# A change to a kernel

A Trainium2 kernel in raw Bass. Each change is traced through the code before it is run; then its result is given, and at the end why.

## The inputs

From the reference program:

~~~python
D_MODEL = 1024
BATCH = 1
SEQ = 256
DEPTH = 4
DEC_BATCH = 8
DEC_SEQ = 1
PAST_LEN = 256
PAGE_SIZE = 128
N_MIXERS = 3
EPS = 1e-6
NEG = -1e30
TINY = 1e-30
D_FF = 2816
CONV_W = 3
HEAD_DIM = 64
NSA_HEADS = 16
NSA_GROUPS = 4
NSA_HPG = NSA_HEADS // NSA_GROUPS
CMP_BLOCK = 32
SEL_BLOCK = 64
CMP_PER_SEL = SEL_BLOCK // CMP_BLOCK
N_SEL = 8
WINDOW = 512
NSA_QB = 64
FORCE_SCORE = 1e4
NSA_QW = NSA_HEADS * HEAD_DIM
NSA_KVW = NSA_GROUPS * 6 * HEAD_DIM
NSA_IN = NSA_QW + NSA_KVW + NSA_HEADS * 3
DIFF_HEADS = 8
DIFF_KV_HEADS = 4
DIFF_REP = DIFF_HEADS // DIFF_KV_HEADS
DIFF_QW = DIFF_HEADS * 2 * HEAD_DIM
DIFF_IN = DIFF_QW + DIFF_KV_HEADS * 4 * HEAD_DIM
DIFF_QB = 128
N_CONV = (DEPTH + 2) // 3
N_NSA = (DEPTH + 1) // 3
N_DIFF = DEPTH // 3
kernel_name = 'hybrid_conv_nsa_diffattn_decoder_step'
_drawn_inputs = setup_inputs
def setup_inputs(seed: int = 0) -> dict:
    key = jax.random.key(seed)
    ks = jax.random.split(key, 24)
    f32 = jnp.float32
    def nrm(k, shape, scale):
        return jax.random.normal(k, shape, f32) * scale
    n_pages = PAST_LEN // PAGE_SIZE
    n_used = DEC_BATCH * n_pages
    n_phys = n_used + (n_used + 3) // 4
    w_buf = min(WINDOW, PAST_LEN)
    page_table = jax.random.permutation(ks[6], n_phys)[:n_used].reshape(DEC_BATCH, n_pages).astype(jnp.int32)
    return {
        'x_prompt': nrm(ks[0], (BATCH, SEQ, D_MODEL), 1.0),
        'x_sample': nrm(ks[1], (DEC_BATCH, DEC_SEQ, D_MODEL), 1.0),
        'state_conv': nrm(ks[2], (N_CONV, DEC_BATCH, CONV_W - 1, D_MODEL), 1.0),
        'cache_nsa': nrm(ks[3], (N_NSA, n_phys, PAGE_SIZE, NSA_GROUPS, 4 * HEAD_DIM), 1.0),
        'state_nsa_win': nrm(ks[4], (N_NSA, DEC_BATCH, w_buf, NSA_GROUPS, 2 * HEAD_DIM), 1.0),
        'cache_diff': nrm(ks[5], (N_DIFF, n_phys, PAGE_SIZE, DIFF_KV_HEADS, 4 * HEAD_DIM), 1.0),
        'page_table': page_table,
        'norm_g': 1.0 + nrm(ks[7], (DEPTH, 6, D_MODEL), 0.02),
        'ffn_w_in': nrm(ks[8], (DEPTH, 2, D_MODEL, 2 * D_FF), D_MODEL ** -0.5),
        'ffn_w_out': nrm(ks[9], (DEPTH, 2, D_FF, D_MODEL), D_FF ** -0.5),
        'conv_w_in': nrm(ks[10], (N_CONV, D_MODEL, 3 * D_MODEL), D_MODEL ** -0.5),
        'conv_w': nrm(ks[11], (N_CONV, CONV_W, D_MODEL), CONV_W ** -0.5),
        'conv_w_out': nrm(ks[12], (N_CONV, D_MODEL, D_MODEL), D_MODEL ** -0.5),
        'nsa_w_in': nrm(ks[13], (N_NSA, D_MODEL, NSA_IN), D_MODEL ** -0.5),
        'nsa_w_cmp': nrm(ks[14], (N_NSA, 2, CMP_BLOCK, HEAD_DIM), CMP_BLOCK ** -0.5),
        'nsa_w_out': nrm(ks[15], (N_NSA, NSA_QW, D_MODEL), NSA_QW ** -0.5),
        'diff_w_in': nrm(ks[16], (N_DIFF, D_MODEL, DIFF_IN), D_MODEL ** -0.5),
        'diff_lambda': nrm(ks[17], (N_DIFF, 4, HEAD_DIM), 0.1),
        'diff_subln_g': 1.0 + nrm(ks[18], (N_DIFF, 2 * HEAD_DIM), 0.02),
        'diff_w_out': nrm(ks[19], (N_DIFF, DIFF_QW, D_MODEL), DIFF_QW ** -0.5),
    }
def setup_inputs(seed=0):
    import zlib
    import numpy as np
    out = dict(_drawn_inputs(seed))
    spreads = {}
    factors = {}
    for name, (base, spread) in spreads.items():
        noise = np.random.default_rng([zlib.crc32(name.encode()), seed]).standard_normal(out[name].shape)
        drawn = base * np.exp(spread * noise) if base else spread * noise
        out[name] = __import__('jax').numpy.asarray(drawn.astype(out[name].dtype))
    for name, factor in factors.items():
        out[name] = (out[name] * factor).astype(out[name].dtype)
    return out
~~~

## The kernel

This version passes the check below. Parts that the changes do not touch are left out, as marked.

~~~python
import math
from contextlib import ExitStack
import concourse.bass as bass
from concourse import mybir
F32 = mybir.dt.float32
F32R = mybir.dt.float32r
BF16 = mybir.dt.bfloat16
I32 = mybir.dt.int32
ALU = mybir.AluOpType
ACT = mybir.ActivationFunctionType
AX_X = mybir.AxisListType.X
P = 128
D_MODEL = 1024
SEQ = 256
DEC = 8
T = SEQ + DEC
DEPTH = 4
# ... lines 18 to 20 left out
HEAD = 64
GROUPS = 4
CMP_BLOCK = 32
N_CMP = SEQ // CMP_BLOCK
# ... lines 25 to 27 left out
NC = D_MODEL // P
NF = D_FF // P
HC = 4
GT = 4
GC = GT * P
RING = 4
# ... lines 34 to 39 left out
TOK = [(0, P), (P, P), (SEQ, DEC)]
def lam_init(layer):
    return 0.8 - 0.6 * math.exp(-0.3 * layer)
class Group:
    def __init__(self, kind, n, unit0, units, sub, index, tiles=GT):
        self.kind, self.n, self.unit0, self.units, self.sub, self.index, self.tiles = \
# ... lines 46 to 51 left out
    subs, unit, index, attends, convs, hlow = [], 0, 0, 0, 0, 0
# ... lines 53 to 88 left out
def trunk_kernel(nc, x_prompt, x_sample, state_conv, cache_nsa, state_nsa_win, cache_diff, page_table,
# ... lines 90 to 93 left out
    subs, stage_order = make_plan()
    stage_of = {item: n for n, item in enumerate(stage_order)}
    n_norm = DEPTH * 6 * NC
    n_convw = 2 * 3 * NC
    gain_rows = n_norm + n_convw + 1
    cols_b = gain_rows - P
    ctx = ExitStack()
    with ctx:
        base = (nc.sbuf_base + 31) // 32 * 32
        cursor = [base]
        def place(name, shape, dt=F32, at=None):
            size = (math.prod(shape[1:]) * (2 if dt == BF16 else 4) + 31) // 32 * 32
            if at is None:
                at = cursor[0]
                cursor[0] += size
            return nc.alloc_sbuf_tensor_at(name, shape, dt, offset=at)
        def sem(name):
            return ctx.enter_context(nc.semaphore(name))
# ... lines 112 to 126 left out
        arena = cursor[0]
# ... lines 128 to 134 left out
        ident = place("ident", [P, P])
# ... lines 136 to 138 left out
        gains = place("gains", [P, gain_rows])
        conv_state = place("conv_state", [P, NC, 32])
        cmp_w = place("cmp_w", [P, CMP_BLOCK])
        cmp_w_tok = place("cmp_w_tok", [P, P])
        cmp_ok = place("cmp_ok", [P, 2, N_CMP])
        cmp_bias = place("cmp_bias", [P, 2, N_CMP])
# ... lines 145 to 153 left out
        minus_half = place("minus_half", [P, 32])
        pages = place("pages", [1, 16], I32)
        conv_tok = place("conv_tok", [18, D_MODEL], at=cursor[0])
        kv_sample = place("kv_sample", [DEC, NSA_KVW])
        small = place("small", [P, 288])
# ... lines 159 to 161 left out
        gates = small[:, 0:144].rearrange("p (t c) -> p t c", t=3)
        gate_rows = small[:, 144:147]
        lam = small[:, 147:148]
        neg_lam = small[:, 148:149]
# ... lines 166 to 171 stand in the diff
        sub_v, sub_r = small[:, 16:32], small[:, 0:16]
        mx, nmx, esum, coef = (small[:, 176 + 16 * k:192 + 16 * k].rearrange("p (b c) -> p b c", b=4)
                               for k in range(4))
        tok_in = place("tok_in", [P, 3, D_MODEL], at=arena)
        gain_a = place("gain_a", [P, P], at=arena + 12288)
        gain_b = place("gain_b", [cols_b, P], at=arena + 12800)
        state_tok = place("state_tok", [32, D_MODEL], at=arena + 13312)
        cmp_tok = place("cmp_tok", [CMP_BLOCK, P], at=arena + 17408)
        lam_in = place("lam_in", [P, 4, HEAD], at=arena + 17920)
# ... lines 181 to 185 left out
        q_t = place("q_t", [P, NC, T], at=y_at)
        o_tok = place("o_tok", [P, 2, D_MODEL], at=sq_at)
        z_prompt = place("z_prompt", [P, NC, SEQ], at=sq_at)
        k_odd = place("k_odd", [P, GROUPS, 2, SEQ], at=tmp_at)
        kv_t = place("kv_t", [P, NSA_KVT, T], at=arena)
        kv_tok = place("kv_tok", [P, 2, NSA_KVW], at=arena + 12672)
        probs = place("probs", [P, 2, 4, SEQ], at=arena + 24960)
# ... lines 193 to 199 stand in the diff
        cmp_s = place("cmp_s", [P, 2, 16, N_CMP], at=arena + 33152)
        cmp_e = place("cmp_e", [P, 2, 16, N_CMP], at=arena + 34176)
        cmp_m = place("cmp_m", [P, 2, 16], at=arena + 35200)
        cmp_pt = place("cmp_pt", [P, 2, P], at=arena + 36224)
# ... lines 204 to 221 left out
        ps = ctx.enter_context(nc.psum_tensor("ps", [P, 8, 512], F32))
# ... lines 223 to 227 left out
        x_updated = sem("x_updated")
# ... lines 229 to 246 left out
        post_added = sem("post_added")
        y_scaled = sem("y_scaled")
        conv_step = sem("conv_step")
# ... lines 250 to 255 stand in the diff
        pool_step = sem("pool_step")
        init_turned = sem("init_turned")
        init_copied = sem("init_copied")
        x_turned = sem("x_turned")
        lam_exp = sem("lam_exp")
# ... lines 261 to 320 left out
        dve_const = sem("dve_const")
        lam_summed = sem("lam_summed")
# ... lines 323 to 389 left out
        for s in subs:
# ... lines 391 to 394 left out
            if s.kind == "diff":
                a, b = value_home(s)
                homes["diff"] = [place("v_diff_a", [P, 4, 2, GROUPS, P], at=a),
                                 place("v_diff_b", [P, 4, 2, GROUPS, P], at=b)]
        @block.gpsimd
# ... lines 400 to 405 stand in the diff
            fill(tmp[:, 0, 0:256], 0.0)
            fill(tmp[:, 1, 0:256], 0.0)
            fill(tmp[:, 2, 0:32], 0.0)
            fill(mean_col[:, 0:1], 1.0 / D_MODEL)
# ... lines 410 to 415 left out
            pool.wait_ge(pool_step, n[0])
            def select(t, pattern, op, fill, base, mult):
                nc.gpsimd.affine_select(out=t, in_=t, compare_op=op, fill=fill, base=base,
                                        pattern=pattern, channel_multiplier=mult).then_inc(pool_step, 1)
                n[0] += 1
# ... lines 421 to 427 stand in the diff
            copy(causal[:, :], tmp[:, 0, 0:P])
            select(cmp_ok[:, :, :], [[P, 2], [-CMP_BLOCK, N_CMP]], ALU.is_ge, 0.0, -(CMP_BLOCK - 1), 1)
            nc.gpsimd.tensor_scalar(cmp_bias[:, :, :], cmp_ok[:, :, :], -1.0, -NEG, ALU.add, ALU.mult)\
# ... lines 431 to 444 left out
            for norm in range(2 * len(subs)):
                s = subs[norm // 2]
                if norm % 2 == 0:
                    for c in range(1, NC):
# ... lines 449 to 451 left out
                        nc.gpsimd.tensor_tensor(sum_pre[:, :], sum_pre[:, :] if c > 1 else sq[:, 0, :], sq[:, c, :],
                                                ALU.add).then_inc(pre_summed, 1)
                if s.kind == "nsa" and norm % 2:
                    for b in range(s.cache_units):
# ... lines 456 to 461 left out
                        if b < DEC:
                            page = wstage[:, t % RING, :, :].rearrange("p (t g) (h c) -> p t (g h) c", t=2, c=256)
                            keys = page[:, :, :, 128:192]
                        else:
                            keys = wstage[:, t % RING, 0:2, :].rearrange("p t (g c) -> p t g c", g=GROUPS)[:, :, :, 0:HEAD]
                        nc.gpsimd.tensor_copy(k_pairs[:, b % 2, :, :, :], keys).then_inc(keys_paired, 1)
# ... lines 468 to 474 left out
                if s.kind == "diff" and norm % 2:
                    pool.wait_ge(sub_var, 1)
                    nc.gpsimd.tensor_tensor(sub_r, sub_v, minus_half[:, 0:16], ALU.pow).then_inc(sub_rs, 1)
# ... lines 478 to 481 left out
                nc.gpsimd.tensor_tensor(rs[:, :], var[:, :], minus_half[:, 0:3], ALU.pow).then_inc(rs_ready, 1)
# ... lines 483 to 488 left out
        def _(act):
            split = [0]
            def split_to(upto):
                while split[0] < upto:
                    u = split[0]
                    t = stage_of["w", u]
                    act.wait_ge(loaded[t % RING], 32 * (t // RING + 1))
                    if u >= RING:
                        act.wait_ge(unit_used, u - RING + 1)
                    n, cols = unit_shape[u]
                    nc.scalar.activation(w_high_ring[:, u % RING, 0:n, 0:cols], wstage[:, t % RING, 0:n, 0:cols],
                                         ACT.Copy).then_inc(w_high, 1)
                    split[0] += 1
            def ffn_drain(gate, piece, chunk):
                act.wait_ge(gate_scaled, gate)
# ... lines 504 to 511 stand in the diff
            def attend(s):
# ... lines 513 to 518 stand in the diff
                    nc.scalar.activation(gates[0:DEC, 2, :], g_ps[0:DEC, 2, :], ACT.Tanh, scale=0.5)\
                        .then_inc(gates_tanh, 1)
                act.wait_ge(conv_stored, 16 * stores["conv_stored"])
                for n, (tt, j) in enumerate(BATCHES[kind]):
                    rows_n = TOK[tt][1]
                    dst = kv_tok[:, tt, 512 * j:512 * j + 512] if tt < 2 else kv_sample[:, 512 * j:512 * j + 512]
                    act.wait_ge(tok_turned, b0 + n + 1)
                    nc.scalar.activation(dst, ps[0:rows_n, n % 6, :], ACT.Copy).then_inc(tok_copied, 1)
# ... lines 527 to 539 left out
                if kind == "nsa":
# ... lines 541 to 545 left out
                    nc.scalar.activation(cmp_e[:, :, :, :], cmp_s[:, :, :, :], ACT.Exp, scale=SCALE).then_inc(cmp_exp, 1)
# ... lines 547 to 553 left out
                def keep_values(b):
# ... lines 555 to 558 left out
                    if kind == "diff":
                        dst, src = homes["diff"][b // 4][:, b % 4, :, :, :], page[:, :, :, 128:256]
                    elif b < DEC:
                        dst, src = homes["sel"][:, b, :, :, :], page[:, :, :, 192:256]
# ... lines 563 to 565 left out
                    nc.scalar.activation(dst, src, ACT.Copy).then_inc(cache_kept, 1)
# ... lines 567 to 571 left out
                for n in range(len(tasks) + 1):
                    if kind == "nsa" and n == DEC:
                        copy_scores(0)
                    if n < len(tasks):
                        m, keys = n0 + n, P * (tasks[n][0] + 1)
# ... lines 577 to 612 left out
                else:
                    act.wait_ge(z_turned, 1)
                    z = ps[:, 0:4, :].rearrange("p a (b t) -> p (a b) t", b=2)
# ... lines 616 to 627 stand in the diff
                    split_to(s.ins[0].end + 2)
                    ffn_drain(gates0 + 1, pieces0 + 1, slice(0, 2))
                    u0 = split[0]
# ... lines 631 to 685 left out
        def _(dve):
            V = nc.vector
            split = [0]
            def low_part(u, n, cols):
                V.tensor_tensor(w_low_ring[:, u % RING, 0:n, 0:cols],
                                wstage[:, stage_of["w", u] % RING, 0:n, 0:cols],
                                w_high_ring[:, u % RING, 0:n, 0:cols].bitcast(F32), ALU.subtract).then_inc(w_low, 1)
            def split_to(upto):
                while split[0] < upto:
                    u = split[0]
                    dve.wait_ge(w_high, u + 1)
                    low_part(u, *unit_shape[u])
                    split[0] += 1
            steps = {}
            def chain(ins, signal):
                steps[signal.name] = steps.get(signal.name, 0) + 1
                ins.then_inc(signal, 1)
                dve.wait_ge(signal, steps[signal.name])
# ... lines 704 to 719 left out
            def norm_var(norm):
                dve.wait_ge(stats_done, norm + 1)
                b = norm_bank(norm)
                V.tensor_scalar(var[:, 0:2], ps[:, b, 0:2], EPS, None, ALU.add).then_inc(var_ready, 1)
                V.tensor_scalar(var[0:DEC, 2:3], ps[0:DEC, b, 2:3], EPS, None, ALU.add).then_inc(var_ready, 1)
            def norm_copy(s):
                dve.wait_ge(bcast_done, 2 * s.i + 1)
                V.tensor_copy(r_pre[:, :], ps[:, norm_bank(2 * s.i), 8:8 + T]).then_inc(rstd_ready, 1)
                dve.wait_ge(rstd_ready, s.i + 1)
            def low_x(s, c):
                dve.wait_ge(x_updated, NC * s.i + c + 1)
                dve.wait_ge(x_high, NC * s.i + c + 1)
# ... lines 732 to 769 stand in the diff
            def conv_filter(s, c):
                for dst, taps in ((y[:, c, 0:SEQ], [u_prompt[:, c, j:j + SEQ] for j in range(3)]),
                                  (y[:, c, SEQ:T], [u_sample[:, c, j, :] for j in range(3)])):
                    chain(V.tensor_scalar(dst, taps[0], conv_tap(s, 0, c), None, ALU.mult), conv_step)
# ... lines 774 to 776 left out
            def drain(s, g):
                dve.wait_ge(unit_used, g.end)
                if g.kind in ("q", "kv"):
                    dst = (q_t if g.kind == "q" else kv_t)
# ... lines 781 to 785 left out
                elif g.kind == "conv_cv":
# ... lines 787 to 794 left out
                    dve.wait_ge(psum_drained, g.index + 1)
# ... lines 796 to 808 left out
                elif g.kind == "conv_b":
# ... lines 810 to 813 left out
                    dve.wait_ge(psum_drained, g.index + 1)
# ... lines 815 to 818 left out
            def attend(s):
                kind = s.kind
                n0, tasks = task0[kind], TASKS[kind]
                def step(ins):
                    chain(ins, att_step)
                def decode_queries():
                    src = q_t[:, :, SEQ:T]
                    dst = q_dec[:, :].rearrange("p (b c k) -> p c b k", b=DEC, k=2)
                    if kind == "diff":
                        step(V.memset(q_dec[:, :], 0.0))
                        step(V.tensor_copy(dst[0:64, :, :, 0], src[0:64]))
                        V.tensor_copy(dst[64:128, :, :, 1], src[64:128]).then_inc(dec_q, 1)
                    else:
                        step(V.memset(q_pair[:, :], 0.0))
                        step(V.tensor_copy(dst[0:64, :, :, 0], src[0:64]))
                        step(V.tensor_copy(dst[0:64, :, :, 1], src[64:128]))
                        by_pair = lambda t: t.rearrange("p (j e h) -> p j e h", e=2, h=4)
# ... lines 836 to 841 stand in the diff
                    step(V.tensor_tensor(cmp_prod[:, :, :, :],
                                         groups_t[:, :, 0, 0:SEQ].rearrange("p g (n l) -> p g n l", l=CMP_BLOCK),
# ... lines 844 to 850 stand in the diff
                    V.tensor_copy(k_odd[64:128, :, 1, :], groups_t[0:64, :, 2, 0:SEQ]).then_inc(keys_odd, 1)
                    dve.wait_ge(gates_tanh, 2)
                    for t, n in ((slice(0, 2), P), (slice(2, 3), DEC)):
                        V.tensor_scalar(gates[0:n, t, :], gates[0:n, t, :], 0.5, 0.5, ALU.mult, ALU.add)\
                            .then_inc(gates_ready, 1)
                    dve.wait_ge(cmp_turned, 1)
                    V.tensor_tensor(vc_diag[:, :, :], ps[:, 6, 0:HEAD].unsqueeze(1).broadcast_to([P, 16, HEAD]),
# ... lines 858 to 868 stand in the diff
                        .then_inc(cmp_shifted, 1)
                    dve.wait_ge(cmp_exp, 1)
                    step(V.tensor_tensor(cmp_e[:, :, :, :], cmp_e[:, :, :, :],
# ... lines 872 to 879 left out
                def task_max(n):
                    m, keys = n0 + n, P * (tasks[n][0] + 1)
# ... lines 882 to 887 left out
                def task_mix(n):
                    m, (qt, br, g) = n0 + n, tasks[n]
                    keys = P * (qt + 1)
# ... lines 891 to 901 left out
                    else:
                        step(V.tensor_scalar(cf[:, 2:4], cf[:, 2:4], lam, -1.0, ALU.mult, ALU.mult))
                        step(mix())
                        V.tensor_tensor(maps[:, 0:2, :], maps[:, 0:2, :], maps[:, 2:4, :], ALU.add).then_inc(at_mixed, 1)
                def task_add(n):
                    m, (qt, br, g) = n0 + n, tasks[n]
                    dve.wait_ge(at_pv, m + 1)
                    if kind == "diff":
                        V.tensor_copy(o_tok[:, qt, 256 * g:256 * g + 256], ps[:, 6, 0:256]).then_inc(at_scaled, 1)
# ... lines 911 to 1003 left out
                else:
# ... lines 1005 to 1019 left out
                    V.tensor_scalar(s_mx[0][0:64, :], ps[0:64, 6, 0:1], EPS, None, ALU.add).then_inc(sub_var, 1)
# ... lines 1021 to 1025 left out
            for s in subs:
# ... lines 1027 to 1031 left out
                if s.kind == "ffn":
                    gates0, pieces0, g1 = s.ffn * (NF // 2), s.h_before, s.ins[1]
                    ffn_drain(s.ins[0].set, s.ins[0].end, s.ins[0].index, gates0, pieces0, slice(0, 2))
                    u0 = split[0]
                    with dve.Fori(0, (NF // 2 - 1) // 2) as i:
                        for k in range(2):
# ... lines 1038 to 1041 left out
                            ffn_drain(s.ins[1 + k].set, i * 4 + s.ins[1 + k].end, i * 2 + (g1.index + k), i * 2 + (gates0 + 1 + k),
# ... lines 1043 to 1053 left out
                V.tensor_reduce(sum_post[:, :], sq[:, 0:GT, :].rearrange("p c t -> p t c"),
                                AX_X, ALU.add).then_inc(psum_drained, 1)
                dve.wait_ge(psum_drained, s.outs[0].index + 1)
# ... lines 1057 to 1071 left out
                for c in range(NC):
                    dve.wait_ge(y_scaled, NC * s.i + c + 1)
                    V.tensor_tensor(x[:, c, :], x[:, c, :], y[:, c, :], ALU.add).then_inc(x_updated, 1)
# ... lines 1075 to 1078 left out
                if s.i + 1 < len(subs):
                    dve.wait_ge(x_updated, NC * (s.i + 2))
                    low_x(subs[s.i + 1], NC - 1)
        @block.tensor
        def _(pe):
            MM = nc.tensor.matmul
            TR = nc.tensor.transpose
# ... lines 1086 to 1098 left out
            def norm_bcast(norm):
                pe.wait_ge(rs_ready, 3 * (norm + 1))
                b = norm_bank(norm)
                for tt, (t0, n) in enumerate(TOK):
                    out = ps[:, b, 8 + t0:8 + t0 + n]
                    MM(out, rs_hi[0:n, tt:tt + 1].broadcast_to([n, P]), ident_r[0:n, 0:n], start=(tt == 0), stop=False,
                       skip_group_check=True)
                    mm = MM(out, rs_lo[0:n, tt:tt + 1].broadcast_to([n, P]), ident_r[0:n, 0:n], start=False, stop=True,
                            skip_group_check=True)
# ... lines 1108 to 1113 stand in the diff
                    pe.wait_ge(w_low, u + 1)
                    if second and k == 0:
                        for tile in range(GT):
# ... lines 1117 to 1122 left out
                    else:
                        for j in range(HC):
# ... lines 1125 to 1135 left out
                                            stop=(c == NC - 1))
                                continue
                            for tile in range(g.tiles):
# ... lines 1139 to 1159 stand in the diff
                pe.wait_ge(psum_drained, s.ins[-1].index + 1)
                if kind == "nsa":
                    for tt, (t0, n) in enumerate(TOK):
                        mm = TR(ps[0:n, 7, P * tt:P * tt + P], gate_t1[:, t0:t0 + n], ident[:, :])
                    mm.then_inc(gates_turned, 1)
                for n, (tt, j) in enumerate(BATCHES[kind]):
                    t0, rows_n = TOK[tt]
# ... lines 1167 to 1171 left out
                pe.wait_ge(tok_copied, b0 + len(BATCHES[kind]))
                if kind == "nsa":
                    pe.wait_ge(cmp_keys, 1)
# ... lines 1175 to 1187 stand in the diff
                    for qt in range(2):
                        mm = TR(ps[:, 7, P * qt:P * qt + P], cmp_e[:, qt, :, :].rearrange("p h n -> p (h n)"), ident[:, :])
                    mm.then_inc(cmp_pt_done, 1)
                    pe.wait_ge(cmp_pt_copied, 1)
                    pe.wait_ge(cmp_vals, 1)
                    for c in range(NC):
                        mm = MM(ps[:, c // 2, 256 * (c % 2):256 * (c % 2) + 256],
                                vc_diag[:, 2 * c:2 * c + 2, :].rearrange("p h d -> p (h d)"),
                                cmp_pt[:, :, :].rearrange("p t q -> p (t q)"), start=True, stop=True,
                                skip_group_check=True)
# ... lines 1198 to 1200 left out
                def task_scores(n):
# ... lines 1202 to 1204 left out
                    keys = P * (qt + 1)
                    for i in range(4):
                        odd, a = i // 2, i % 2
# ... lines 1208 to 1211 left out
                        bank, col = 2 * (m % 2) + odd, 256 * a
                        MM(ps[:, bank, col:col + keys], q_t[64 * odd:64 * odd + 64, 2 * g + a, P * qt:P * qt + P], k,
                           start=(a == 0), stop=False, skip_group_check=True)
                    for i in range(4):
                        bank, col = 2 * (m % 2) + i // 2, 256 * (i % 2) + P * qt
                        mm = MM(ps[:, bank, col:col + P], ident_b[:, :], causal[:, :], start=False, stop=True,
                                skip_group_check=True)
                    mm.then_inc(at_scores, 1)
                def task_turn(n):
# ... lines 1221 to 1224 left out
                    for i in range(4 if kind == "nsa" else 2):
                        for kt in range(qt + 1):
                            col = 256 * (i % 2) + P * kt
# ... lines 1228 to 1251 left out
                    tiles = [(q, 0), (q, 1)] if kind == "nsa" else [(q // 2, 2 * (q % 2)), (q // 2, 2 * (q % 2) + 1)]
# ... lines 1253 to 1361 left out
                if kind == "nsa":
                    pe.wait_ge(kc_copied, 1)
                    MM(ps[:, 4, 0:256], q_dec[0:64, :], kc_dec[0:64, :], start=True, stop=False, skip_group_check=True)
                    MM(ps[:, 4, 0:256], ident_b[:, :], own_cmp[:, :, :].rearrange("p j n -> p (j n)"),
                       start=False, stop=True, skip_group_check=True).then_inc(dec_scores, 1)
# ... lines 1367 to 1379 left out
                else:
# ... lines 1381 to 1387 left out
                    MM(ps[0:64, 6, 0:1], o_dec[:, 0:64], mean_col[:, 1:2], start=True, stop=True).then_inc(sub_stats, 1)
# ... lines 1389 to 1391 left out
            for s in subs:
# ... lines 1393 to 1395 left out
                pe.wait_ge(psum_drained, g0.index)
                norm_stats(2 * s.i, sum_pre)
                group_units(s, g1)
                if s.kind == "ffn":
                    with pe.Fori(0, (NF // 2 - 3) // 2) as i:
                        for k in range(2):
                            g = s.ins[2 + k]
                            pe.wait_ge(psum_drained, i * 2 + (g.index - 1))
# ... lines 1404 to 1418 left out
                for g in s.outs:
                    pe.wait_ge(psum_drained, g.index - 1)
# ... lines 1421 to 1442 left out
                pe.wait_ge(psum_drained, s.outs[1].index + 1)
# ... lines 1444 to 1446 left out
                if s.kind == "conv":
                    pe.wait_ge(conv_gathered, s.conv + 1)
                    b = 4 * s.outs[0].set
                    pe.wait_ge(psum_drained, s.outs[0].index + 1)
# ... lines 1451 to 1454 left out
            pe.wait_ge(x_updated, NC * (len(subs) + 1))
            for c in range(6):
                tt, half = c // 2, c % 2
                t0, n = TOK[tt]
                for j in range(4):
                    mm = TR(ps[0:n, c, P * j:P * j + P], x[:, 4 * half + j, t0:t0 + n], ident[:, :])
# ... lines 1461 to 1483 stand in the diff
                kind, n = stage_order[t - RING]
                if kind == "w":
                    sp.wait_ge(w_low, n + 1)
                else:
                    if n < 2 * DEC:
                        sp.wait_ge(keys_paired, n + 1)
                    else:
                        sp.wait_ge(cache_turned, pieces_to(n))
                    sp.wait_ge(cache_kept, n + 1)
                    if n < DEC:
                        sp.wait_ge(cache_prod, n + 1)
            def load(t, *parts):
                for dst, src in parts:
                    sp.dma_start(dst, src).then_inc(loaded[t % RING], 16)
            def chunks(t, w, k0, n, c0, cols=GC):
# ... lines 1499 to 1505 left out
            for s in subs:
# ... lines 1507 to 1524 left out
                if s.kind == "ffn":
                    load_in(s.ins[0])
                    load_in(s.ins[1])
                    g2 = s.ins[2]
                    cols = w_in.rearrange("(c p) (m n) -> m p c n", p=P, n=256)
                    with sp.Fori(0, (NF // 2 - 3) // 2) as i:
                        for k in range(4):
                            t0 = stage_of["w", g2.unit0 + k]
                            sp.wait_ge(w_low, i * 4 + (g2.unit0 + k - RING + 1))
                            for half, off in ((0, 0), (1, NF // 2)):
                                m = i * 2 + (2 + k // 2 + off)
                                sp.dma_start(wstage[:, t0 % RING, :, 256 * half:256 * half + 256],
                                             cols[bass.ds(m, 1), :, HC * (k % 2):HC * (k % 2) + HC, :]
                                             .rearrange("m p c n -> (m p) c n")).then_inc(loaded[t0 % RING], 16)
# ... lines 1539 to 1548 left out
                for g, k in outs[:2]:
                    load_out(g, k)
                if s.cache_units:
# ... lines 1552 to 1558 stand in the diff
                        for pg in range(N_PAGES):
                            page = sp.value_load(pages[0:1, 2 * b + pg:2 * b + pg + 1], min_val=0,
                                                 max_val=cache.shape[0] - 1)
# ... lines 1562 to 1564 left out
                    for b in range(DEC if s.kind == "nsa" else 0):
# ... lines 1566 to 1568 left out
                        for kt in range(2):
                            sp.dma_start(wstage[:, t % RING, kt, :], win[:, kt, :]).then_inc(loaded[t % RING], 16)
# ... lines 1571 to 1576 left out
            for signal in (gates_out, tok_stored, conv_stored, win_moved, y_stored):
                sp.wait_ge(signal, 16 * stores[signal.name])
# ... lines 1579 to 1599 left out
~~~

## The check

Each version is built for the chip and then run in the instruction-level simulator with its race detector on. The run must end, and the outputs must be finite and agree with the reference within bounds. A version can fail by a data race, a semaphore race, a deadlock, NaN or inf, wrong values, a read of memory that it has not written, or a refusal by the build. The simulator fills memory that was never written with NaN and refuses most reads of bytes that still belong to an earlier tile.

## Change 1, to the kernel above

~~~diff
--- before.py
+++ after.py
@@ -166,6 +166,7 @@
         even_row = small[:, 149:150]
         dec_sign = small[:, 150:151]
         s_mx, s_nmx, s_sum, s_coef = ([small[:, 161 + 3 * k + r:162 + 3 * k + r] for r in range(3)] for k in range(4))
+        warm = small[:, 151:152]
         lam_s = small[:, 156:158]
         lam_e = small[:, 158:160]
         sub_gain = small[:, 160:161]
@@ -193,7 +194,7 @@
         probs_t = place("probs_t", [P, 2, 4, 2, P], at=arena + 33152)
         vc_diag = place("vc_diag", [P, 16, HEAD], at=arena + 41344)
         kc_t = place("kc_t", [P, GROUPS, N_CMP], at=arena + 45440)
-        kc_odd = place("kc_odd", [P, GROUPS, N_CMP], at=arena + 45568)
+        kc_diag = place("kc_diag", [P, GROUPS, 2, N_CMP], at=arena + 46208)
         vc_rep = place("vc_rep", [P, GROUPS, 4, N_CMP], at=arena + 45696)
         gate_t1 = place("gate_t1", [P, T], at=sq_at)
         cmp_prod = place("cmp_prod", [P, GROUPS, N_CMP, CMP_BLOCK], at=arena + 24960)
@@ -250,6 +251,10 @@
         conv_gathered = sem("conv_gathered")
         conv_turned = sem("conv_turned")
         conv_copied = sem("conv_copied")
+        ident_ready = sem("ident_ready")
+        gains_loaded = sem("gains_loaded")
+        gains_turned = sem("gains_turned")
+        gains_copied = sem("gains_copied")
         small_loaded = sem("small_loaded")
         xs_loaded = sem("xs_loaded")
         consts_ready = sem("consts_ready")
@@ -400,6 +405,9 @@
         def _(pool):
             fill = lambda t, v: nc.gpsimd.memset(t, v).then_inc(pool_step, 1)
             fill(ident[:, :], 0.0)
+            pool.wait_ge(pool_step, 1)
+            nc.gpsimd.affine_select(out=ident[:, :], in_=ident[:, :], compare_op=ALU.not_equal, fill=1.0, base=0,
+                                    pattern=[[-1, P]], channel_multiplier=1).then_inc(ident_ready, 1)
             fill(cmp_ok[:, :, :], 1.0)
             fill(head_of_row[:, :], 1.0)
             fill(block_of_row[:, :], 1.0)
@@ -421,7 +429,7 @@
                 pool.wait_ge(pool_step, n[0])
             def copy(dst, src):
                 nc.gpsimd.tensor_copy(dst, src).then_inc(consts_ready, 1)
-            select(ident[:, :], [[-1, P]], ALU.not_equal, 1.0, 0, 1)
+            pool.wait_ge(ident_ready, 1)
             copy(ident_b[:, :], ident[:, :])
             copy(ident_r[:, :], ident[:, :])
             select(tmp[:, 0, 0:P], [[-1, P]], ALU.is_ge, NEG, 0, 1)
@@ -504,8 +512,8 @@
                 nc.scalar.activation(tanh_t, gate_t, ACT.Tanh, scale=0.5).then_inc(tanh_done, 1)
                 act.wait_ge(h_full, piece)
                 nc.scalar.activation(h_hi[:, chunk, :], prod_t, ACT.Copy).then_inc(h_high, 1)
-            def new_x(s):
-                for c in range(NC):
+            def new_x(s, chunks=range(NC)):
+                for c in chunks:
                     act.wait_ge(x_updated, NC * s.i + c + 1)
                     nc.scalar.activation(x_hi[:, c, :], x[:, c, :], ACT.Copy, scale=pre_gain(s, c)).then_inc(x_high, 1)
                     nc.scalar.activation(sq[:, c, :], x[:, c, :], ACT.Square).then_inc(x_squared, 1)
@@ -513,6 +521,8 @@
                 kind = s.kind
                 tiles, b0, n0 = KV_TILES[kind], batch0[kind], task0[kind]
                 if kind == "nsa":
+                    act.wait_ge(lam_summed, 2)
+                    nc.scalar.activation(lam_e, lam_s, ACT.Exp).then_inc(lam_exp, 1)
                     act.wait_ge(gates_turned, 1)
                     g_ps = ps[:, 7, 0:3 * P].rearrange("p (t c) -> p t c", t=3)[:, :, P - 48:P]
                     nc.scalar.activation(gates[:, 0:2, :], g_ps[:, 0:2, :], ACT.Tanh, scale=0.5).then_inc(gates_tanh, 1)
@@ -616,12 +626,23 @@
                 nc.scalar.activation(h_hi[:, 0:NC, 0:SEQ], z, ACT.Copy, scale=scale).then_inc(z_high, 1)
                 act.wait_ge(dec_placed, s.attend + 1)
                 nc.scalar.activation(h_hi[:, 0:NC, SEQ:T], z_dec[:, :, :], ACT.Copy, scale=scale).then_inc(z_high, 1)
-            act.wait_ge(small_loaded, 192)
+            act.wait_ge(pool_step, 12)
+            nc.scalar.activation(warm, minus_half[:, 0:1], ACT.Exp)
+            act.wait_ge(xs_loaded, 32)
+            small_in = lambda dst, src: act.dma_start(dst, src).then_inc(small_loaded, 16)
+            small_in(lam_in[:, :, :].rearrange("p a d -> p (a d)"),
+                     diff_lambda.rearrange("a b d -> a (b d)").broadcast_to([P, 4 * HEAD]))
+            small_in(state_tok[:, :], state_conv.rearrange("v b s n -> (v b s) n"))
+            small_in(cmp_tok[:, :].rearrange("l (k d) -> l k d", k=2), nsa_w_cmp[0].rearrange("k l d -> l k d"))
+            for n in range(4):
+                small_in(cmp_w_tok[32 * n:32 * n + 32, :].rearrange("l (k d) -> l k d", k=2),
+                         nsa_w_cmp[0].rearrange("k l d -> l k d"))
+            small_in(pages[:, :], page_table.rearrange("(a b) n -> a (b n)", a=1))
+            split_to(1)
+            act.wait_ge(gains_copied, 1)
+            new_x(subs[0], range(0, 4))
             split_to(2)
-            act.wait_ge(lam_summed, 2)
-            nc.scalar.activation(lam_e, lam_s, ACT.Exp).then_inc(lam_exp, 1)
-            act.wait_ge(init_copied, 5)
-            new_x(subs[0])
+            new_x(subs[0], range(4, NC))
             for s in subs:
                 if s.kind == "ffn":
                     gates0, pieces0 = s.ffn * (NF // 2), s.h_before
@@ -732,38 +753,38 @@
                 V.scalar_tensor_tensor(out=x_lo[:, c, :], in0=x[:, c, :], scalar=pre_gain(s, c),
                                        in1=x_hi[:, c, :].bitcast(F32), op0=ALU.mult, op1=ALU.subtract)\
                     .then_inc(x_low, 1)
-            dve.wait_ge(small_loaded, 192)
+            def copy_x(c):
+                dve.wait_ge(x_turned, c + 1)
+                V.tensor_copy(x[:, c, :], ps[:, c % 7, 0:T]).then_inc(x_updated, 1)
+            for c in range(NC - 1):
+                copy_x(c)
+            dve.wait_ge(gains_turned, 1)
+            V.tensor_copy(gains[:, :], ps[:, 7, 0:gain_rows]).then_inc(gains_copied, 1)
+            copy_x(NC - 1)
+            dve.wait_ge(gains_copied, 1)
+            halves = gains[:, 0:n_norm].rearrange("p (l j c) -> p l j c", l=DEPTH, j=6)
+            V.tensor_scalar(halves[:, :, 1, :], halves[:, :, 1, :], 0.5, None, ALU.mult).then_inc(gains_copied, 1)
+            V.tensor_scalar(halves[:, :, 5, :], halves[:, :, 5, :], 0.5, None, ALU.mult).then_inc(gains_copied, 1)
+            dve.wait_ge(gains_copied, 3)
+            split_to(1)
+            for c in range(4):
+                low_x(subs[0], c)
+            split_to(2)
+            for c in range(4, NC):
+                low_x(subs[0], c)
+            dve.wait_ge(init_turned, 1)
+            V.tensor_copy(cmp_w[:, :], ps[:, 4, 256:288]).then_inc(init_copied, 1)
+            V.tensor_copy(conv_state[:, :, :], ps[:, 5, 0:256].rearrange("p (c r) -> p c r", c=NC))\
+                .then_inc(init_copied, 1)
+            dve.wait_ge(small_loaded, 128)
             dve.wait_ge(consts_ready, 6)
             V.tensor_tensor(lam_p[:, :, :], lam_in[:, 0:4:2, :], lam_in[:, 1:4:2, :], ALU.mult).then_inc(lam_summed, 1)
             dve.wait_ge(lam_summed, 1)
             V.tensor_reduce(lam_s, lam_p[:, :, :], AX_X, ALU.add).then_inc(lam_summed, 1)
             V.tensor_reduce(even_row, even_tmp[:, :], AX_X, ALU.max).then_inc(dve_const, 1)
             steps["dve_const"] = 1
-            dve.wait_ge(init_turned, 1)
-            V.tensor_copy(gains[:, :], ps[:, 0, 0:gain_rows]).then_inc(init_copied, 1)
-            V.tensor_copy(cmp_w[:, :], ps[:, 0, 256:288]).then_inc(init_copied, 1)
-            V.tensor_copy(conv_state[:, :, :], ps[:, 1, 0:256].rearrange("p (c r) -> p c r", c=NC))\
-                .then_inc(init_copied, 1)
-            dve.wait_ge(init_copied, 3)
-            halves = gains[:, 0:n_norm].rearrange("p (l j c) -> p l j c", l=DEPTH, j=6)
-            V.tensor_scalar(halves[:, :, 1, :], halves[:, :, 1, :], 0.5, None, ALU.mult).then_inc(init_copied, 1)
-            V.tensor_scalar(halves[:, :, 5, :], halves[:, :, 5, :], 0.5, None, ALU.mult).then_inc(init_copied, 1)
-            dve.wait_ge(init_copied, 5)
-            dve.wait_ge(lam_exp, 1)
-            chain(V.tensor_tensor(lam, lam_e[:, 0:1], lam_e[:, 1:2], ALU.subtract), dve_const)
-            chain(V.tensor_scalar(lam, lam, lam_init(2), None, ALU.add), dve_const)
-            chain(V.tensor_scalar(dec_sign, lam, 1.0, None, ALU.add), dve_const)
-            chain(V.tensor_tensor(dec_sign, dec_sign, even_row, ALU.mult), dve_const)
-            chain(V.tensor_tensor(dec_sign, dec_sign, lam, ALU.subtract), dve_const)
-            chain(V.tensor_scalar(sub_gain, gains[:, gain_rows - 1:gain_rows], 1.0 - lam_init(2), None, ALU.mult),
-                  dve_const)
-            for c in range(NC):
-                dve.wait_ge(x_turned, c + 1)
-                V.tensor_copy(x[:, c, :], ps[:, c, 0:T]).then_inc(x_updated, 1)
-            split_to(2)
-            for c in range(NC):
-                dve.wait_ge(x_updated, NC)
-                low_x(subs[0], c)
+            dve.wait_ge(lam_summed, 2)
+            dve.wait_ge(dve_const, 1)
             def conv_tap(s, j, c):
                 k = n_norm + (3 * s.conv + j) * NC + c
                 return gains[:, k:k + 1]
@@ -836,6 +857,15 @@
                         step(V.tensor_copy(by_pair(q_pair[0:64, :])[:, :, 0, :], by_pair(q_dec[0:64, :])[:, :, 0, :]))
                         V.tensor_copy(by_pair(q_pair[64:128, :])[:, :, 1, :], by_pair(q_dec[0:64, :])[:, :, 1, :])\
                             .then_inc(dec_q, 1)
+                if kind == "nsa":
+                    dve.wait_ge(lam_exp, 1)
+                    chain(V.tensor_tensor(lam, lam_e[:, 0:1], lam_e[:, 1:2], ALU.subtract), dve_const)
+                    chain(V.tensor_scalar(lam, lam, lam_init(2), None, ALU.add), dve_const)
+                    chain(V.tensor_scalar(dec_sign, lam, 1.0, None, ALU.add), dve_const)
+                    chain(V.tensor_tensor(dec_sign, dec_sign, even_row, ALU.mult), dve_const)
+                    chain(V.tensor_tensor(dec_sign, dec_sign, lam, ALU.subtract), dve_const)
+                    chain(V.tensor_scalar(sub_gain, gains[:, gain_rows - 1:gain_rows], 1.0 - lam_init(2), None, ALU.mult),
+                          dve_const)
                 dve.wait_ge(psum_drained, s.ins[-1].index + 1)
                 if kind == "nsa":
                     groups_t = kv_t[:, :, :].rearrange("p (g k) t -> p g k t", k=3)
@@ -844,7 +874,9 @@
                                          cmp_w[:, :].unsqueeze(1).unsqueeze(1).broadcast_to(
                                              [P, GROUPS, N_CMP, CMP_BLOCK]), ALU.mult))
                     step(V.tensor_reduce(kc_t[:, :, :], cmp_prod[:, :, :, :], AX_X, ALU.add))
-                    step(V.tensor_copy(kc_odd[64:128, :, :], kc_t[0:64, :, :]))
+                    step(V.memset(kc_diag[:, :, :, :], 0.0))
+                    step(V.tensor_copy(kc_diag[0:64, :, 0, :], kc_t[0:64, :, :]))
+                    step(V.tensor_copy(kc_diag[64:128, :, 1, :], kc_t[0:64, :, :]))
                     V.tensor_copy(vc_rep[64:128, :, :, :], kc_t[64:128, :, :].unsqueeze(2).broadcast_to(
                         [64, GROUPS, 4, N_CMP])).then_inc(cmp_keys, 1)
                     V.tensor_copy(k_odd[64:128, :, 0, :], groups_t[0:64, :, 1, 0:SEQ]).then_inc(keys_odd, 1)
@@ -858,11 +890,9 @@
                                     head_of_row[:, :].unsqueeze(2).broadcast_to([P, 16, HEAD]), ALU.mult)\
                         .then_inc(cmp_vals, 1)
                     dve.wait_ge(cmp_scores, 1)
-                    for qt in range(2):
-                        step(V.tensor_tensor(
-                            cmp_s[:, qt, :, :].rearrange("p (a k) n -> p a k n", k=2),
-                            ps[:, 4:6, 64 * qt:64 * qt + 64].rearrange("p k (a n) -> p a k n", n=N_CMP),
-                            cmp_bias[:, qt, :].unsqueeze(1).unsqueeze(1).broadcast_to([P, 8, 2, N_CMP]), ALU.add))
+                    step(V.tensor_tensor(cmp_s[:, :, :, :],
+                                         ps[:, 4, 0:256].rearrange("p (q h n) -> p q h n", q=2, n=N_CMP),
+                                         cmp_bias[:, :, :].unsqueeze(2).broadcast_to([P, 2, 16, N_CMP]), ALU.add))
                     step(V.tensor_reduce(cmp_m[:, :, :], cmp_s[:, :, :, :], AX_X, ALU.max))
                     m_all = cmp_m[:, :, :].unsqueeze(3).broadcast_to([P, 2, 16, N_CMP])
                     V.tensor_tensor(cmp_s[:, :, :, :], cmp_s[:, :, :, :], m_all, ALU.subtract)\
@@ -1108,6 +1138,9 @@
                 mm.then_inc(bcast_done, 1)
             def group_units(s, g):
                 first_of_sub, second = g is s.ins[0], g is s.ins[1]
+                if g.index == 1:
+                    pe.wait_ge(init_copied, 2)
+                    pe.wait_ge(gains_copied, 1)
                 if g.index >= 2:
                     pe.wait_ge(psum_drained, g.index - 1)
                 for k, u in enumerate(range(g.unit0, g.end)):
@@ -1139,21 +1172,27 @@
                                 mm = products(4 * g.set + tile, u, j, tile, x_hi[:, c, :], x_lo[:, c, :],
                                               c == 0, c == NC - 1)
                     mm.then_inc(unit_used, 1)
-            pe.wait_ge(small_loaded, 192)
+            def turn_x(c):
+                for tt, (t0, n) in enumerate(TOK):
+                    mm = TR(ps[:, c % 7, t0:t0 + n], tok_in[0:n, tt, c * P:c * P + P], ident[0:n, 0:n])
+                mm.then_inc(x_turned, 1)
+            pe.wait_ge(ident_ready, 1)
+            pe.wait_ge(xs_loaded, 32)
+            for c in range(NC - 1):
+                turn_x(c)
+            pe.wait_ge(gains_loaded, 64)
+            TR(ps[:, 7, 0:P], gain_a[:, :], ident[:, :])
+            TR(ps[:, 7, P:P + cols_b], gain_b[:, :], ident[0:cols_b, 0:cols_b]).then_inc(gains_turned, 1)
+            pe.wait_ge(x_updated, 1)
+            turn_x(NC - 1)
+            pe.wait_ge(x_updated, NC - 1)
+            pe.wait_ge(small_loaded, 128)
+            TR(ps[:, 4, 256:288], cmp_tok[:, :], ident[0:32, 0:32])
+            for c in range(NC):
+                mm = TR(ps[:, 5, 32 * c:32 * c + 32], state_tok[:, c * P:c * P + P], ident[0:32, 0:32])
+            mm.then_inc(init_turned, 1)
+            pe.wait_ge(x_updated, NC)
             pe.wait_ge(consts_ready, 6)
-            TR(ps[:, 0, 0:P], gain_a[:, :], ident[:, :])
-            TR(ps[:, 0, P:P + cols_b], gain_b[:, :], ident[0:cols_b, 0:cols_b])
-            TR(ps[:, 0, 256:288], cmp_tok[:, :], ident[0:32, 0:32])
-            for c in range(NC):
-                mm = TR(ps[:, 1, 32 * c:32 * c + 32], state_tok[:, c * P:c * P + P], ident[0:32, 0:32])
-            mm.then_inc(init_turned, 1)
-            pe.wait_ge(xs_loaded, 32)
-            pe.wait_ge(init_copied, 3)
-            for c in range(NC):
-                for tt, (t0, n) in enumerate(TOK):
-                    mm = TR(ps[:, c, t0:t0 + n], tok_in[0:n, tt, c * P:c * P + P], ident[0:n, 0:n])
-                mm.then_inc(x_turned, 1)
-            pe.wait_ge(x_updated, NC)
             def attend(s):
                 kind = s.kind
                 n0, b0, tasks = task0[kind], batch0[kind], TASKS[kind]
@@ -1175,13 +1214,11 @@
                     TR(ps[:, 6, 0:HEAD], vc_rep[64:128, :, :, :].rearrange("p g h n -> p (g h n)"),
                        ident[64:128, 64:128]).then_inc(cmp_turned, 1)
                     for qt in range(2):
-                        for h in range(16):
-                            g, odd = h // 4, h % 2
-                            keys = kc_odd[64:128, g, :] if odd else kc_t[0:64, g, :]
-                            col = 64 * qt + N_CMP * (h // 2)
-                            mm = MM(ps[:, 4 + odd, col:col + N_CMP],
-                                    q_t[64 * odd:64 * odd + 64, h // 2, P * qt:P * qt + P], keys,
-                                    start=(qt == 0 and h < 2), stop=True, skip_group_check=True)
+                        for c in range(NC):
+                            col = P * qt + 2 * N_CMP * c
+                            mm = MM(ps[:, 4, col:col + 2 * N_CMP], q_t[:, c, P * qt:P * qt + P],
+                                    kc_diag[:, c // 2, :, :].rearrange("p k n -> p (k n)"), start=True, stop=True,
+                                    skip_group_check=True)
                     mm.then_inc(cmp_scores, 1)
                     pe.wait_ge(cmp_probs, 1)
                     pe.wait_ge(gates_tanh, 2)
@@ -1461,23 +1498,14 @@
                 mm.then_inc(y_turned, 1)
         @block.sync
         def _(sp):
-            sp.dma_start(pages[:, :], page_table.rearrange("(a b) n -> a (b n)", a=1)).then_inc(small_loaded, 16)
-            g2 = norm_g.rearrange("l j (c p) -> (l j c) p", p=P)
-            sp.dma_start(gain_a[:, :], g2[0:P, :]).then_inc(small_loaded, 16)
-            sp.dma_start(gain_b[0:n_norm - P, :], g2[P:n_norm, :]).then_inc(small_loaded, 16)
-            sp.dma_start(gain_b[n_norm - P:cols_b - 1, :], conv_w.rearrange("v j (c p) -> (v j c) p", p=P))\
-                .then_inc(small_loaded, 16)
-            sp.dma_start(gain_b[cols_b - 1:cols_b, :], diff_subln_g).then_inc(small_loaded, 16)
-            sp.dma_start(state_tok[:, :], state_conv.rearrange("v b s n -> (v b s) n")).then_inc(small_loaded, 16)
-            sp.dma_start(cmp_tok[:, :].rearrange("l (k d) -> l k d", k=2), nsa_w_cmp[0].rearrange("k l d -> l k d"))\
-                .then_inc(small_loaded, 16)
-            for n in range(4):
-                sp.dma_start(cmp_w_tok[32 * n:32 * n + 32, :].rearrange("l (k d) -> l k d", k=2),
-                             nsa_w_cmp[0].rearrange("k l d -> l k d")).then_inc(small_loaded, 16)
-            sp.dma_start(lam_in[:, :, :].rearrange("p a d -> p (a d)"),
-                         diff_lambda.rearrange("a b d -> a (b d)").broadcast_to([P, 4 * HEAD])).then_inc(small_loaded, 16)
             sp.dma_start(tok_in[:, 0:2, :], x_prompt[0].rearrange("(t p) n -> p t n", p=P)).then_inc(xs_loaded, 16)
             sp.dma_start(tok_in[0:DEC, 2, :], x_sample.rearrange("b t n -> (b t) n")).then_inc(xs_loaded, 16)
+            g2 = norm_g.rearrange("l j (c p) -> (l j c) p", p=P)
+            sp.dma_start(gain_a[:, :], g2[0:P, :]).then_inc(gains_loaded, 16)
+            sp.dma_start(gain_b[0:n_norm - P, :], g2[P:n_norm, :]).then_inc(gains_loaded, 16)
+            sp.dma_start(gain_b[n_norm - P:cols_b - 1, :], conv_w.rearrange("v j (c p) -> (v j c) p", p=P))\
+                .then_inc(gains_loaded, 16)
+            sp.dma_start(gain_b[cols_b - 1:cols_b, :], diff_subln_g).then_inc(gains_loaded, 16)
             def slot_free(t):
                 if t < RING:
                     return
@@ -1552,7 +1580,7 @@
                     cache = cache_nsa[0] if s.kind == "nsa" else cache_diff[0]
                     cv = cache.rearrange("g p h n -> g p (h n)")
                     if s.kind == "nsa":
-                        sp.wait_ge(small_loaded, 192)
+                        sp.wait_ge(small_loaded, 128)
                     for b in range(DEC):
                         t = stage_of["c", s.cache0 + b]
                         slot_free(t)
~~~

### Trace

1. The hunks, in order.
 - `warm = small[:, 151:152]` is new.
 - `kc_odd` becomes `kc_diag` at arena+46208.
 - Four semaphores are added.
 - Pool builds `ident` early and signals `ident_ready`; the later select becomes a wait.
 - `new_x` takes a chunk range.
 - ACT does `lam_exp` in the nsa `attend`. At start it runs a warm Exp, issues the small DMAs, then interleaves `split_to` and `new_x`.
 - DVE start-up is reordered: x copies from banks c % 7, gains from bank 7, `cmp_w` and `conv_state` from banks 4 and 5. The lambda chain moves into the nsa `attend`.
 - DVE builds `kc_diag`, and `cmp_s` comes from bank 4 in one instruction.
 - PE waits `init_copied` 2 and `gains_copied` 1 at group index 1. Its start-up is reordered and its scores use K=128.
 - SP loses the small DMAs, and its pages wait becomes 128.

2. DMA counts. `small_in` is called for `lam_in`, `state_tok`, `cmp_tok`, four times for `cmp_w_tok`, and for `pages`: 8 × 16 = 128, which all three waiters use. `gains_loaded` has 4 DMAs = 64, and `xs_loaded` 2 = 32. Every wait takes the full total, as the Trainium skill demands of DMA semaphores, so no partial count can pass one.

3. Gain sizes. n_norm = 4·6·8 = 192, n_convw = 48, gain_rows = 241, cols_b = 113. `gain_b` rows 0:64, 64:112 and 112:113 are all loaded. The transposes fill bank 7 columns 0:128 and 128:241, and DVE copies 241. `gain_b` spans 12800 to 13252, before `state_tok` at 13312.

4. Ident. Pool fills it, waits `pool_step` 1 (the only increment issued so far), selects, and increments `ident_ready`. PE waits `ident_ready` before its first TR, and Pool waits it before the copies. The fills still add the same number to `pool_step`; the removed select also removed its own `n[0] += 1`, so later counts stay consistent.

5. Does `act.wait_ge(pool_step, 12)` cover `minus_half`? Eight fills are printed, and the remaining ones lie in lines 410 to 415. If there are four, 12 is all of them. Later selects also raise the count, so the wait can be met in any case. Those deciding lines are left out. `warm` occupies column 151, between `dec_sign` at 150 and `lam_s` at 156, and nobody reads it.

6. PSUM trips at start. c=0: PE writes bank 0, and DVE copies after `x_turned` 1. c=6 uses bank 6. The gains go to bank 7, untouched so far. c=7 returns to bank 0 behind `pe.wait_ge(x_updated, 1)`, so copy 0 has finished. PE then waits `x_updated` 7 before bank 4 (columns 256:288) and bank 5, whose x copies are numbers 5 and 6. DVE may be in bank 7 or 0 at that time, which are other banks. Group 0 in set 0 (banks 0 to 3) starts after `x_updated` 8. No bank has two engines there.

7. Does group 1 hit banks 4 to 7 too early? It waits `init_copied` 2 (banks 4 and 5 read) and `gains_copied` 1 (bank 7 read, and bank 6 before it on the FIFO engine). `norm_stats(0, sum_pre)` precedes this wait, in `norm_bank(0)`, whose definition is left out. For bank 7 the statistics follow squares that ACT makes after `gains_copied` 1, so that bank is safe; for bank 4 or 5 the DVE copies would not be ordered before it. The printed lines do not settle which bank it is.

8. Can start-up lock? DVE does copies 0 to 6, which need only PE. The gains need SP. Copy 7 needs `x_updated` 1. `split_to(1)` needs ACT's unit 0, which ACT does after its DMA issues, without waiting on DVE. `low_x(0..3)` needs `x_high` 1 to 4, which ACT does after `gains_copied` 1, already given. ACT's `split_to(2)` and chunks 4 to 7 mirror DVE's order. PE's `small_loaded` wait depends on ACT's DMAs, issued early. The chain ends.

9. Gains in use while being halved: ACT reads `pre_gain` after `gains_copied` 1, while DVE rewrites j=1 and j=5. The name `pre_gain` and the halving of output gains point to j = 0, 2, 4 for reading, which are different columns. The definition is left out. DVE itself waits 3 before `low_x`.

10. Removed wait: DVE used to wait `init_copied` 3 before later reads of `cmp_w` and `conv_state`. Is there a substitute? After both copies DVE issues the `lam_p` multiply and the reduce, then waits `lam_summed` 2 and `dve_const` 1. Those signals come from later instructions on the same strict FIFO, where the skill says the next operation starts after the pipe empties, so the copies are complete. Group 1's PE wait also reaches `init_copied` directly.

11. Arena lifetimes. `lam_in`, `cmp_tok` and `state_tok` are now read later, while ACT writes `x_hi` and `sq`. `x_hi` and `sq` are placed by the cursor before `arena = cursor[0]`, so neither reaches those tiles. The main-loop drains on DVE follow its init reads.

12. Lambda chain. ACT waits `lam_summed` 2, long since given, and signals `lam_exp` as the first act of `attend`. DVE waits it after the decode queries, having no ACT request that depends on what follows. `steps["dve_const"]` is 1, so the chain counts 2 to 7. nsa precedes diff, the user of `lam` and `sub_gain`.

13. `kc_diag`. Size 4·2·8·4 = 256 bytes from 46208; `vc_rep` is 512 bytes ending at 46208. Tiles in lines 204 to 221 cannot be seen. The memset covers all 128 partitions, then rows 0:64 k=0 and rows 64:128 k=1 are written, each step chained, before `cmp_keys`, which PE awaits.

14. Score layout. c=0, qt=0: columns 0:16 hold heads 0 and 1, 8 blocks each; the zero halves remove the other head. c=5, qt=1: columns 208:224, heads 10 and 11, group c // 2 = 2 = 10 // 4. c=7, qt=1 ends at 256. DVE reads (q h n) as 2 × 16 × 8, with head h at column 128q + 8h, which agrees. Each matmul has `start=True`; the skill says this clears bits, not data, so disjoint columns keep their values. Bias broadcasts to [P, 2, 16, 8], with one PSUM input.

15. Weighing: the counts, orders and layouts close on the printed lines. The riskiest access is the reuse of banks 4 and 5 for late DVE reads, closed for group 1 by `pe.wait_ge(init_copied, 2)`. What remains open is `norm_bank(0)` and the tiles around arena+46208. The forecast is a pass, with a race as the likeliest alternative.

Verdict before the run: it passes the check (chance of passing: 77 in 100).

### Result

The version passed the check.

## Why change 1 passed

A near version read memory that it had not written, or went out of bounds:

~~~text
RuntimeError: Attempt to read data for sbuf tensor kc_diag_108 (id: 65) accessed memory that's potentially conflicting with
  - vc_rep_109 (line 109, 
~~~

From that version to this one:

~~~diff
--- before.py
+++ after.py
@@ -195,5 +195,5 @@
         vc_diag = place("vc_diag", [P, 16, HEAD], at=arena + 41344)
         kc_t = place("kc_t", [P, GROUPS, N_CMP], at=arena + 45440)
-        kc_diag = place("kc_diag", [P, GROUPS, 2, N_CMP], at=arena + 45440 + 640)
+        kc_diag = place("kc_diag", [P, GROUPS, 2, N_CMP], at=arena + 46208)
         vc_rep = place("vc_rep", [P, GROUPS, 4, N_CMP], at=arena + 45696)
         gate_t1 = place("gate_t1", [P, T], at=sq_at)
~~~

The tightest spot is the home of the new `kc_diag`. By the code, `vc_rep`, shape `[P, GROUPS, 4, N_CMP]`, takes 4·4·8·4 = 512 bytes per partition from 45696, so it ends at 46208. `kc_diag`, shape `[P, GROUPS, 2, N_CMP]`, takes 4·2·8·4 = 256 bytes. The line that keeps it right is `at=arena + 46208`: it starts on the byte after `vc_rep`, and nothing printed reuses 46208 to 46464.

The near version used `arena + 45440 + 640`, which is 46080. Its tile ran to 46336 and shared 46080 to 46208, 128 bytes, with `vc_rep`. On DVE the `kc_diag` copies come first, then `V.tensor_copy(vc_rep[64:128, ...])`. When PE later reads `kc_diag`, those bytes belong to `vc_rep`. The message names that pair: a read of `kc_diag_108` conflicting with `vc_rep_109`.

The rule is the checker's, as stated with the check: most reads of bytes that still belong to another tile are refused. The damage would also be real: `vc_rep` lands on the first 128 bytes of `kc_diag` in partitions 64 to 127, which hold groups 0 and 1, whose k = 1 entries are the odd heads' keys (not run).

On a chip. No chip run of this version is shown, and a pass in the simulator leaves that open.

The trace in hindsight. Step 13 decided it: `vc_rep` ends at 46208, where `kc_diag` begins.

Step 3 is false in "`gain_b` spans 12800 to 13252": a row of P floats is 512 bytes, so it ends at 13312, exactly where `state_tok` starts.

Step 10 is weak in "the next operation starts after the pipe empties": the Vector engine page calls the drain a start-to-start gap, not a visibility fence. The copies are complete all the same, by DVE's own waits on `lam_summed` 2 and `dve_const` 1, which later DVE instructions raise. `pe.wait_ge(init_copied, 2)`, whose matmuls DVE's later drains wait on, is a second path.

Step 12 is false in "DVE waits it after the decode queries": only the definition of `decode_queries` precedes that wait.

Steps 5, 7, 9, 11 and 13 leaned on unprinted lines. In the simulator the pass settles step 7's `norm_bank(0)` doubt and step 13's about tiles after 46208.

To carry over. When a tile placed at a hand-written offset is replaced by a larger one, add up the end of every neighbour in bytes per partition, from the free dimensions only, and compare it with the new start.
